# A change to a kernel

A Trainium2 kernel in raw Bass. Each change is traced through the code before it is run; then its result is given, and at the end why.

## The inputs

From the reference program:

~~~python
D_MODEL = 1024
BATCH = 1
SEQ = 512
DEPTH = 1
D_MIX = D_MODEL
D_S5 = D_MIX // 2
S5_GROUP = 16
N_S5_GROUPS = D_S5 // S5_GROUP
S5_STATE = 64
D_GDN = D_MIX - D_S5
GDN_HEAD_DIM = 128
N_GDN_HEADS = D_GDN // GDN_HEAD_DIM
CONV_WIDTH = 4
CHUNK = 64
D_IN = D_S5 + 4 * D_GDN + 2 * N_GDN_HEADS
N_EXPERT_GROUPS = 4
EXPERTS_PER_GROUP = 8
N_EXPERTS = N_EXPERT_GROUPS * EXPERTS_PER_GROUP
TOP_K_IN_GROUP = 2
D_EXPERT = D_MODEL // 4
N_MOD = 6
EPS = 1e-6
DEPTH_2 = 2
N_META = 16
BLOCK = 128
PAD = BLOCK - N_META
D_RNN = D_MODEL
LRU_BLOCKS = 8
LRU_BS = D_RNN // LRU_BLOCKS
LRU_C = 8.0
CONV_A = 4
N_Q_HEADS = 16
N_KV_HEADS = 2
HEAD_DIM = 64
Q_PER_KV = N_Q_HEADS // N_KV_HEADS
WINDOW = 128
Q_DIM = N_Q_HEADS * HEAD_DIM
KV_DIM = N_KV_HEADS * HEAD_DIM
EVEN_IN = 2 * D_RNN + Q_DIM + 2 * KV_DIM
EVEN_MIX = D_RNN + Q_DIM
D_SSM = 2 * D_MODEL
SSD_HEADDIM = 64
SSD_HEADS = D_SSM // SSD_HEADDIM
SSD_GROUPS = 8
SSD_HPG = SSD_HEADS // SSD_GROUPS
SSD_STATE = 128
CONV_C = 4
def setup_inputs(seed=0):
    out = dict(first_inputs(seed))
    for name, value in second_inputs(seed + 1).items():
        if name != "x":
            out[name + "_2"] = value
    return out
def setup_inputs(seed=0):
    import zlib
    import numpy as np
    out = dict(_drawn_inputs(seed))
    spreads = {}
    factors = {'norm1_g': 3.403,
     'lam_re': 64.0,
     'log_step': 101.464,
     's5_b_re': 158.568,
     's5_b_im': 150.832,
     's5_c_re': 167.456,
     's5_c_im': 157.536,
     'w_glu': 2.837,
     'b_glu': 64.0,
     'gdn_norm_g': 3.889,
     'l0_lru_b_a_2': 33.578,
     'l0_lru_b_x_2': 8.0,
     'l0_ffn_conv_b_2': 5.375,
     'l1_ssm_conv_b_2': 7.726,
     'l1_ffn_conv_b_2': 8.0,
     'norm2_g': 6.214,
     'lam_im': 35.304}
    for name, (base, spread) in spreads.items():
        noise = np.random.default_rng([zlib.crc32(name.encode()), seed]).standard_normal(out[name].shape)
        drawn = base * np.exp(spread * noise) if base else spread * noise
        out[name] = jnp.asarray(drawn.astype(out[name].dtype))
    for name, factor in factors.items():
        out[name] = (out[name] * factor).astype(out[name].dtype)
    return out
~~~

## The kernel

This version passes the check below. Parts that the changes do not touch are left out, as marked.

~~~python
from contextlib import ExitStack
import numpy as np
import concourse.bass as bass
from concourse import mybir
F32 = mybir.dt.float32
I32 = mybir.dt.int32
U32 = mybir.dt.uint32
ALU = mybir.AluOpType
# ... lines 9 to 15 stand in the diff
META = 16
T2 = SEQ + META
# ... lines 18 to 20 left out
S5_TILES = 16
HEADS = 4
CHUNKS = SEQ // P
LEVELS = 7
EXPERTS = 32
# ... lines 26 to 44 stand in the diff
Q_HEADS = 16
HEAD = 64
Q_TILES = Q_HEADS * HEAD // P
# ... lines 48 to 50 left out
SSD_H = 32
CH2 = [(0, META)] + [(META + P * i, P) for i in range(4)]
WSLOTS = 4
UNIT = 16 * P
# ... lines 55 to 62 left out
U0, Q0, ENDED, _q = {}, {}, [], 0
for _name, _units, _tiles, _ended in STAGES:
    U0[_name], Q0[_name] = len(ENDED), _q
# ... lines 66 to 68 left out
        ENDED += [("tile_done", 2), ("tile_done", 4)]
        for _m in range(_MOD2 // 2):
            ENDED += [("tile_done", 4 + 2 * (_m + 1)), ("mod_done", _MOD1 + 2 * _m + 1), ("mod_done", _MOD1 + 2 * _m + 2)]
    else:
        ENDED += [("tile_done", _q + _ended(_u)) for _u in range(_units)]
# ... lines 74 to 77 left out
DOWN_K = FF // 2
# ... lines 79 to 86 left out
PCOL, _n = {}, 0
for _name, _w in PARAMS:
    PCOL[_name] = _n
# ... lines 90 to 96 stand in the diff
    _n += _w
NCON = _n
FAR = 1e30
def shape_constants():
    out = np.zeros((P, NCON), np.float32)
    def put(name, a):
        out[:, CCOL[name]:CCOL[name] + a.shape[-1]] = a
# ... lines 104 to 118 left out
    put("dist2", np.concatenate([np.full((P, META), float(P), np.float32), far((dist >= 0) & (dist < P), dist)], 1))
# ... lines 120 to 125 stand in the diff
    with ExitStack() as ctx:
        def sb(name, *shape, dt=F32):
            return ctx.enter_context(nc.sbuf_tensor(name, [P, *shape], dt))
        sems = {}
        def sem(name):
            if name not in sems:
                sems[name] = ctx.enter_context(nc.semaphore(name))
            return sems[name]
        h = sb("h", DT, T2)
        u = sb("u", DT, T2)
        ring = sb("ring", WSLOTS, UNIT)
        par = sb("par", NPAR)
        con = sb("con", NCON)
        sq = sb("sq", 2, T2)
        rs = sb("rs", T2)
        tmp = sb("tmp", 2, T2 + 4)
        mod = sb("mod", 48)
        modg = sb("modg", 2 * DT)
        work = sb("work", WORK)
        ps = ctx.enter_context(nc.psum_tensor("ps", [P, 8, 512], F32))
        def at(off, *shape):
            n = int(np.prod(shape))
            v = work[:, off:off + n]
            if len(shape) == 1:
                return v
            names = " ".join(f"d{i}" for i in range(len(shape)))
            return v.rearrange(f"p ({names}) -> p {names}", **{f"d{i}": s for i, s in enumerate(shape)})
        def pcol(name, i=0, n=1):
            return par[:, PCOL[name] + i:PCOL[name] + i + n]
        def ccol(name, i=0, n=1):
            return con[:, CCOL[name] + i:CCOL[name] + i + n]
        ident, ones, upto, eps = ccol("ident", 0, P), ccol("ones", 0, P), ccol("upto", 0, P), ccol("eps")
        def pair(q, half=0, n=512):
            return ps[:, 2 * (q % 2) + half, 0:n]
        def pair2(q):
            return ps[:, 2 * (q % 2):2 * (q % 2) + 2, 0:HALF]
# ... lines 162 to 168 stand in the diff
        F1 = 12288
        us5 = at(F1, NS5, SEQ)
# ... lines 171 to 178 left out
        tabt = [at(F1 + 9728 + 512 * n, SEQ) for n in range(2)]
        f5 = [at(F1 + 10752 + 512 * n, SEQ) for n in range(2)]
# ... lines 181 to 187 stand in the diff
        beta, gate, csum, gtot, ecs, etail, egt, bcs, sp1, sp2, sp3, sp4 = [
            at(WORK - 64 - 16 * (n + 1), CHUNKS * HEADS) for n in range(12)]
# ... lines 190 to 201 left out
        state = [at(F1 + 16384, HEADS, P), at(6144, HEADS, P)]
# ... lines 203 to 235 stand in the diff
        v_fm = at(13728, T2)
# ... lines 237 to 266 left out
        def _(sp):
            def load_unit(n, slot, waits=True):
                if waits:
                    name, count = ENDED[n - WSLOTS]
                    sp.wait_ge(sem(name), count)
                sp.dma_start(ring[:, slot, :], a["stream"][n]).then_inc(sem(f"unit_loaded{slot}"), 16)
            def stream_first(stage):
                n0, units = U0[stage], dict((s[0], s[1]) for s in STAGES)[stage]
                for n in range(n0, n0 + min(WSLOTS, units)):
                    load_unit(n, n % WSLOTS, n >= WSLOTS)
            def stream_rest(stage):
                n0, units = U0[stage] + WSLOTS, dict((s[0], s[1]) for s in STAGES)[stage] - WSLOTS
                trips = max(units, 0) // WSLOTS
                if trips > 1 and stage != "in1":
                    per = ENDED[n0][1] - ENDED[n0 - WSLOTS][1]
                    with sp.Fori(0, trips) as i:
                        for j in range(WSLOTS):
                            slot = (n0 + j) % WSLOTS
                            sp.wait_ge(sem("tile_done"), i * per + ENDED[n0 + j - WSLOTS][1])
# ... lines 286 to 291 left out
            sp.dma_start(par[:, :], a["params"]).then_inc(sem("inputs_loaded"), 16)
            sp.dma_start(con[:, :], a["consts"]).then_inc(sem("inputs_loaded"), 16)
            sp.dma_start(h[:, :, META:T2], a["x_fm"]).then_inc(sem("inputs_loaded"), 16)
            sp.dma_start(s5w, a["s5"]).then_inc(sem("inputs_loaded"), 16)
# ... lines 296 to 338 stand in the diff
                stream_rest(stage)
            for k in range(DT):
# ... lines 341 to 347 stand in the diff
                pe.wait_ge(sem(f"unit_loaded{n % WSLOTS}"), 16 * (n // WSLOTS + 1))
            def out_tile(q, n, b0, rhs, ncols, free, normed=None):
                pe.wait_ge(sem("tile_read"), free)
                if ncols <= 512:
                    parts = [(0, 0, ncols)]
                else:
                    parts = [(0, 0, ncols // 2), (1, ncols // 2, ncols // 2)]
# ... lines 355 to 361 left out
                m.then_inc(sem("tile_done"), 1)
# ... lines 363 to 371 left out
            pe.wait_ge(sem("inputs_loaded"), INPUTS)
# ... lines 373 to 393 stand in the diff
                n = n0 + t // 2 if t < NS5 else IN1_UNIT[t - NS5]
# ... lines 395 to 404 left out
            def s5_in(j):
# ... lines 406 to 409 left out
                lo = 32 * (j % 4)
# ... lines 411 to 414 left out
            def s5_out(j):
# ... lines 416 to 418 left out
                lo = 32 * (j % 4)
# ... lines 420 to 423 left out
            for j in range(S5_TILES):
                in1(NS5 + j)
                s5_in(j)
                if j == 0:
                    pe.wait_ge(sem("mod_read"), 1)
                mod_unit(MOD2_UNIT[j], 2 * j, 32, 3)
                if j >= 8:
# ... lines 431 to 433 left out
                    pe.matmul(ps[:, 1, 0:SEQ], ones, sq[:, j % 2, 0:SEQ], start=True, stop=True
                              ).then_inc(sem("squares_used"), 1)
# ... lines 436 to 442 stand in the diff
                out_tile(Q0["glu"] + t, U0["glu"], 4 * t, [y5[:, k, :] for k in range(NS5)], SEQ, Q0["glu"] + t + 1)
# ... lines 444 to 450 left out
            for c in range(CHUNKS):
# ... lines 452 to 454 left out
                bank = 4 + 2 * (c % 2)
# ... lines 456 to 459 left out
                m.then_inc(sem("turned"), 1)
# ... lines 461 to 540 left out
                out_tile(Q0["out1"] + t, U0["out1"] + t // 2, 8 * (t % 2), [mix[:, k, :] for k in range(DT)], SEQ,
                         Q0["out1"] + t + 1)
# ... lines 543 to 552 left out
                        pe.wait_ge(sem("xtok_read"), 2 * c + s - 1)
# ... lines 554 to 557 left out
            for c in range(CHUNKS):
                for j in range(c + 1):
                    pe.matmul(ps[:, 1, 32 * c:32 * c + 32], ones if j < c else ccol("strict", 0, P), r32[5][:, j, :],
                              start=(j == 0), stop=(j == c))
# ... lines 562 to 567 stand in the diff
                if s:
# ... lines 569 to 571 left out
                m.then_inc(sem("xt_done"), 1)
            def gate_up(s):
                p = s % 2
                pe.wait_ge(sem("xt_read"), s + 1)
                for n in (2 * s, 2 * s + 1):
# ... lines 577 to 589 stand in the diff
                pe.wait_ge(sem("hidden_ready"), s + 1)
# ... lines 591 to 595 left out
            def down(s):
# ... lines 597 to 603 stand in the diff
                    for k in range(2):
# ... lines 605 to 611 stand in the diff
            gate_up(0)
# ... lines 613 to 620 left out
            pe.wait_ge(sem("moe_ready"), CHUNKS)
# ... lines 622 to 634 left out
                out_tile(q0 + t, n0 + t // 2, 8 * (t % 2), u2, T2, q0 + t + 1, None if t else 3 * DT)
# ... lines 636 to 642 stand in the diff
# ... lines 643 to 660 left out
            ATT = [(c, hp) for c in range(len(CH2)) for hp in range(Q_TILES)]
            def scores(n):
                c, hp = ATT[n]
                lo, cnt = CH2[c]
                if n >= 2:
                    pe.wait_ge(sem("scores_read"), n - 1)
                for e in range(2):
                    rows = slice(64 * e, 64 * e + 64)
# ... lines 669 to 679 left out
            def turn(n):
                c, hp = ATT[n]
# ... lines 682 to 692 left out
            def attend(n):
                c, hp = ATT[n]
                cnt = CH2[c][1]
                pe.wait_ge(sem("prob_turned_read"), n + 1)
# ... lines 697 to 705 stand in the diff
# ... lines 706 to 746 left out
                    m.then_inc(sem("tile_done"), 1)
# ... lines 748 to 830 left out
        def _(act):
# ... lines 832 to 838 left out
            def norm_root(n, ncols, banks=None):
# ... lines 840 to 845 left out
                else:
# ... lines 847 to 863 stand in the diff
# ... lines 864 to 866 left out
                act.activation(rs[:, 0:SEQ], ps[:, 1, 0:SEQ], ACT.Sqrt, bias=eps).then_inc(sem("l2_read"), 1)
            q0 = Q0["in1"]
            for t in range(NS5):
                act.wait_ge(sem("tile_done"), q0 + t + 1)
                act.activation(us5[:, t, :], pair(q0 + t), ACT.Copy).then_inc(sem("tile_read"), 1)
            for j in range(16):
                q = q0 + NS5 + j
                act.wait_ge(sem("tile_done"), q + 1)
# ... lines 875 to 885 left out
                if j >= 8:
                    act.wait_ge(sem("silu_qkv"), j - 7)
                    act.wait_ge(sem("squares_used"), j - 1)
                    act.activation(sq[:, j % 2, 0:SEQ], qkv[:, j - 8, :], ACT.Square).then_inc(sem("squares_ready"), 1)
                    if j > 8:
# ... lines 891 to 897 stand in the diff
            act.wait_ge(sem("softplus_arg"), 1)
            act.activation(sp2, sp2, ACT.Exp).then_inc(sem("softplus_exp"), 1)
            act.wait_ge(sem("softplus_one"), 1)
            act.activation(sp3, sp3, ACT.Ln)
            act.activation(sp4[:, 0:HEADS], pcol("a_log", 0, HEADS), ACT.Exp).then_inc(sem("softplus_ln"), 1)
# ... lines 903 to 906 left out
                act.wait_ge(sem("tile_done"), Q0["glu"] + t + 1)
# ... lines 908 to 939 left out
            for c in range(CHUNKS):
# ... lines 941 to 943 left out
                act.activation(o_gdn[:, :, c * P:(c + 1) * P], ps[:, 6, :].rearrange("p (h n) -> p h n", h=HEADS),
                               ACT.Copy).then_inc(sem("o_read"), 1)
# ... lines 946 to 950 left out
            for c in range(CHUNKS):
                for s in range(2):
# ... lines 953 to 958 stand in the diff
            act.activation(r1[6], r1[6], ACT.Exp).then_inc(sem("choice_exp"), 1)
            def rows_out_of_psum(s):
                act.wait_ge(sem("xt_done"), s + 1)
                if s >= 2:
                    act.wait_ge(sem("gu_done"), s - 1)
                act.activation(xbt[s % 2].rearrange("p k n -> p (k n)").rearrange("p (s n) -> p s n", s=2), ps[:, 2:4, :],
                               ACT.Copy).then_inc(sem("xt_read"), 1)
            def gate_silu(s):
                act.wait_ge(sem("gu_done"), s + 1)
# ... lines 968 to 976 stand in the diff
            for s in range(len(MSTEPS)):
                if s + 1 < len(MSTEPS):
# ... lines 979 to 985 stand in the diff
# ... lines 986 to 991 left out
            def tile_copy(q, out, func=ACT.Copy, scale=1.0):
                act.wait_ge(sem("tile_done"), q + 1)
# ... lines 994 to 1030 left out
            ATT = [(c, hp) for c in range(len(CH2)) for hp in range(Q_TILES)]
# ... lines 1032 to 1062 left out
                    act.wait_ge(sem("tile_done"), q + 1)
# ... lines 1064 to 1074 left out
                            act.wait_ge(sem("tile_done"), i * 4 + (q0 + 2 * j + e + 1))
# ... lines 1076 to 1089 left out
                    act.wait_ge(sem("tile_done"), i * 2 + (q0 + j + 1))
# ... lines 1091 to 1095 left out
                act.wait_ge(sem("tile_done"), t + (q0 + 1))
# ... lines 1097 to 1150 left out
        def _(dve):
            def ts(out, x, s1, s2, op0, op1=None):
                return dve.tensor_scalar(out, x, s1, s2, op0, op1) if op1 is not None else dve.tensor_scalar(out, x, s1, None, op0)
            def tt(out, x, y, op):
                return dve.tensor_tensor(out, x, y, op)
            def stt(out, x, s, y, op0, op1):
                return dve.scalar_tensor_tensor(out=out, in0=x, scalar=s, in1=y, op0=op0, op1=op1)
# ... lines 1158 to 1183 left out
            def log1p_args(x, m, e):
                ts(m, x, 0.0, None, hi_)
# ... lines 1186 to 1200 stand in the diff
            ts(S(2), S(1), INV_2PI, ROUND, mul, add)
# ... lines 1202 to 1210 left out
            dve.drain()
# ... lines 1212 to 1218 stand in the diff
            tt(S(17), li, li, mul)
# ... lines 1220 to 1236 left out
            for n, (p_, q_) in enumerate(((13, 14), (14, 13))):
# ... lines 1238 to 1243 left out
                else:
                    tt(t1, t1, t2, add)
                    dve.drain()
# ... lines 1247 to 1253 stand in the diff
            norm_apply(0, lambda k: modg[:, k:k + 1], lambda k: h[:, k, META:T2], lambda k: u[:, k, 0:SEQ], SEQ,
# ... lines 1255 to 1325 left out
            head_normed(7)
# ... lines 1327 to 1333 stand in the diff
            ch = lambda x: x.rearrange("p (c h) -> p c h", c=CHUNKS)
# ... lines 1335 to 1377 left out
                dve.wait_ge(sem("turned"), c + 1)
# ... lines 1379 to 1392 left out
            dve.wait_ge(sem("turned"), CHUNKS)
# ... lines 1394 to 1399 left out
            for v in range(LEVELS):
                for c in range(CHUNKS):
# ... lines 1402 to 1404 left out
# ... lines 1405 to 1411 stand in the diff
                dve.reciprocal(rs[:, 0:SEQ], rs[:, 0:SEQ])
# ... lines 1413 to 1433 left out
                dve.wait_ge(sem("tile_done"), Q0["out1"] + t + 1)
# ... lines 1435 to 1484 left out
            dve.wait_ge(sem("places_done"), 1)
# ... lines 1486 to 1510 left out
            tt(r32[0], r32[0], e32[0].unsqueeze(1).broadcast_to([P, CHUNKS, EXPERTS]), mul)
# ... lines 1512 to 1517 stand in the diff
            dve.drain()
# ... lines 1519 to 1526 stand in the diff
                    dve.wait_ge(sem("ht_done"), s - 1)
                tt(h_b[:, s % 2, :], silu_b[:, s % 2, :], ps[:, s % 2, D_EXPERT:], mul).then_inc(sem("hidden_ready"), 1)
            def hidden_out_of_psum(s):
                dve.wait_ge(sem("ht_done"), s + 1)
                if s:
                    dve.wait_ge(sem("dn_done"), s)
                dve.tensor_copy(ht_b, ps[:, 4, 0:2 * P].rearrange("p (k n) -> p k n", k=2)).then_inc(sem("ht_read"), 1)
            def rows_ready(s):
                dve.wait_ge(sem("dn_done"), s + 1)
                if s >= 2:
                    dve.wait_ge(sem(f"rows_stored{s % 2}"), 16 * (s // 2))
                dve.tensor_copy(yb[s % 2].rearrange("p (s n) -> p s n", s=2), ps[:, 5:7, :]).then_inc(sem("dn_read"), 1)
# ... lines 1539 to 1560 left out
            dve.drain()
# ... lines 1562 to 1571 stand in the diff
                    ).then_inc(sem("moe_added"), 1)
# ... lines 1573 to 1602 left out
            ATT = [(c, hp) for c in range(len(CH2)) for hp in range(Q_TILES)]
# ... lines 1604 to 1769 left out
        def _(pool):
# ... lines 1771 to 1788 left out
            for v in range(LEVELS):
                mask = ccol("levels", v * P, P).unsqueeze(1).broadcast_to([P, HEADS, P])
                for c in range(CHUNKS):
                    if v == 0:
                        pool.wait_ge(sem("a_ready"), c + 1)
# ... lines 1794 to 1823 stand in the diff
# ... lines 1824 to 1848 left out
    w0 = a["l0_w_in_2"]
    q0 = 2 * LRU * P
    kv = q0 + Q_TILES * P
    kdup = [w0[:, kv + HEAD * h:kv + HEAD * (h + 1)] for h in (0, 0, 1, 1)]
    w0 = np.concatenate([w0[:, :kv], *kdup, w0[:, kv + P:kv + 2 * P]], 1)
# ... lines 1854 to 1856 left out
    parts = [ada[:128], in1[:32], *mixed,
             _blocks(a["w_glu"][0]), _blocks(a["w_out"][0]),
             _pad(_blocks(w0, order0)), _blocks(a["l0_w_out_2"]),
             _blocks(a["l0_ffn_w_up_2"], pairs), _down(a["l0_ffn_w_down_2"]),
             _blocks(np.ascontiguousarray(a["l1_w_in_2"][:, :48 * P])), _blocks(a["l1_w_out_2"]),
             _blocks(a["l1_ffn_w_up_2"], pairs), _down(a["l1_ffn_w_down_2"])]
# ... lines 1863 to 1868 left out
    return np.concatenate([_columns(t) for t in w], 1)
def _params(a):
    pairs = np.array([t for i in range(FF) for t in (i, FF + i)])
    rows = lambda v: np.broadcast_to(np.asarray(v).reshape(1, -1), (P, np.asarray(v).size))
# ... lines 1873 to 1892 left out
    return np.concatenate([values[name] for name, _ in PARAMS], 1)
# ... lines 1894 to 1936 left out
~~~

## The check

Each version is built for the chip and then run in the instruction-level simulator with its race detector on. The run must end, and the outputs must be finite and agree with the reference within bounds. A version can fail by a data race, a semaphore race, a deadlock, NaN or inf, wrong values, a read of memory that it has not written, or a refusal by the build. The simulator fills memory that was never written with NaN and refuses most reads of bytes that still belong to an earlier tile.

## Change 1, to the kernel above

~~~diff
--- before.py
+++ after.py
@@ -9,7 +9,7 @@
 ACT = mybir.ActivationFunctionType
 AX = mybir.AxisListType.X
 P = 128
-WORK = 29990
+WORK = 30720
 D = 1024
 DT = D // P
 SEQ = 512
@@ -26,19 +26,24 @@
 GROUPS = 4
 D_EXPERT = 256
 MROWS = 64
-MSLOTS = 5
 OVER = 16
-MSTEPS = [kind for _ in range(8) for kind in (0, 0, 1)]
-MBASE, MEXPERTS = [], []
+MSTEPS = [0, 0, 0, 0] + 6 * [1, 0, 0] + [1, 1]
+MSLOTS = 6
+MPAIR, MWHICH, MSLOT, MBEFORE, MLOADS = [], [], [], [], []
 for _s, _over in enumerate(MSTEPS):
     _n = MSTEPS[:_s].count(_over)
-    MBASE.append(EXPERTS * MROWS + P * _n if _over else P * _n)
-    MEXPERTS.append((2 * _n, 2 * _n + 1))
-MROWS_ALL = EXPERTS * MROWS + OVER * MROWS
-def moe_slot(n):
-    return n % MSLOTS
-def moe_loads(n):
-    return sum(1 for m in range(n + 1) if m % MSLOTS == n % MSLOTS and not MSTEPS[m // 2])
+    MPAIR.append(EXPERTS // 2 + _n if _over else _n)
+    for _e in range(2):
+        _m = 2 * _n + _e
+        if _over:
+            _slot = 4 + _m % 2 if _m < 14 else _m - 12
+        else:
+            _slot = _m if _m < 6 else (_m - 6) % 4
+        MBEFORE.append(max([_i // 2 for _i, _t in enumerate(MSLOT) if _t == _slot], default=None))
+        MWHICH.append(_m)
+        MSLOT.append(_slot)
+        MLOADS.append(sum(1 for _i, _t in enumerate(MSLOT) if _t == _slot and not MSTEPS[_i // 2]))
+NOWHERE = 4096
 CONV_C = 4
 CONV_F = 3
 LRU = 8
@@ -90,7 +95,8 @@
     _n += _w
 NPAR = _n
 CONSTS = [("ident", P), ("ones", P), ("upto", P), ("levels", LEVELS * P), ("dist1", META + P), ("dist2", META + 2 * P),
-          ("dist0", META), ("strict", P), ("grp_rank", GROUPS), ("exp_rank", EXPERTS), ("row", 1), ("eps", 1), ("ln", 1)]
+          ("dist0", META), ("strict", P), ("grp_rank", GROUPS), ("exp_rank", EXPERTS), ("col", P), ("tok_at", 2 * CHUNKS),
+          ("out_at", 2 * CHUNKS), ("row", 1), ("eps", 1), ("ln", 1)]
 CCOL, _n = {}, 0
 for _name, _w in CONSTS:
     CCOL[_name] = _n
@@ -120,6 +126,10 @@
     put("grp_rank", np.broadcast_to(GROUPS - np.arange(GROUPS, dtype=np.float32), (P, GROUPS)))
     put("exp_rank", np.broadcast_to(EXPERTS - np.arange(EXPERTS, dtype=np.float32), (P, EXPERTS)))
     put("row", i.astype(np.float32))
+    put("col", np.broadcast_to(np.arange(P, dtype=np.float32), (P, P)))
+    token = i + P * (np.arange(2 * CHUNKS) % CHUNKS)[None, :]
+    put("tok_at", (token - NOWHERE).astype(np.float32))
+    put("out_at", (2 * token + np.arange(2 * CHUNKS)[None, :] // CHUNKS - NOWHERE).astype(np.float32))
     put("eps", np.full((P, 1), EPS, np.float32))
     return out
 def program(nc, a):
@@ -162,7 +172,7 @@
         def halves(x):
             return x.rearrange("p (s n) -> p s n", s=2)
         cz = at(0, DT, 63)
-        modrow = at(512, P)[0:32, :]
+        modrow = at(512, P)
         mix = at(0, DT, SEQ)
         z1 = at(4096, HEADS, SEQ)
         qkv = at(6144, 12, SEQ)
@@ -181,7 +191,7 @@
         z5 = [at(F1 + 11776 + 512 * n, SEQ) for n in range(2)]
         p5 = [at(F1 + 12800 + 512 * n, SEQ) for n in range(4)]
         st5 = [[at(F1 + 14848 + 1024 * b + 512 * n, SEQ) for n in range(2)] for b in range(2)]
-        s5s = sb("s5s", 24, S5_TILES)
+        s5s = at(30040, 24, S5_TILES)
         sig = p5[0]
         cbuf = [tmp[:, b, 0:SEQ + 3] for b in range(2)]
         wgate = at(WORK - 64, DT, 8)
@@ -203,33 +213,38 @@
         v_new = at(F1 + 16896, HEADS, P)
         dtmp = tmp[:, 0, 0:SEQ].rearrange("p (h n) -> p h n", h=HEADS)
         egb = tmp[:, 1, 0:SEQ].rearrange("p (h n) -> p h n", h=HEADS)
-        wrouter = sb("wrouter", DT, GROUPS + EXPERTS)
-        zeros = at(F1 + 16896, 512)
-        xtok = ring[:, 0:2, :].rearrange("p s n -> p (s n)").rearrange("p (c n) -> p c n", c=CHUNKS)
-        mw = [at(4096 + 3 * UNIT * n, 3 * UNIT) for n in range(4)]
-        mw.append(ring[:, 0:3, :].rearrange("p s n -> p (s n)"))
+        wrouter = at(29750, DT, GROUPS + EXPERTS)
+        mw = [at(3 * UNIT * n, 3 * UNIT) for n in (1, 2, 3, 0)]
+        mw += [ring[:, 0:3, :].rearrange("p s n -> p (s n)"), at(4 * 3 * UNIT, 3 * UNIT)]
         uf = u[:, :, :].rearrange("p k n -> p (k n)")
         xb = [uf[:, D * p:D * (p + 1)] for p in range(2)]
         xbt = [uf[:, D * (2 + p):D * (3 + p)].rearrange("p (k n) -> p k n", k=DT) for p in range(2)]
-        yb = [at(D * p, D) for p in range(2)]
-        silu_b = at(2048, 2, D_EXPERT)
-        h_b = at(2560, 2, D_EXPERT)
-        ht_b = at(3072, 2, P)
-        ocmp = at(3328, OVER, EXPERTS)
-        R0 = 28672
+        yb = [x.rearrange("p s n -> p (s n)")[:, 0:D] for x in (sq[:, :, :], tmp[:, :, :])]
+        silu_b = ring[:, 3, 0:512].rearrange("p (s n) -> p s n", s=2)
+        h_b = ring[:, 3, 512:1024].rearrange("p (s n) -> p s n", s=2)
+        ht_b = ring[:, 3, 1024:1280].rearrange("p (s n) -> p s n", s=2)
+        slot_row = ring[:, 3, 0:8 * P].rearrange("p (n r) -> p n r", n=2 * CHUNKS)
+        slot_is = ring[:, 3, 1024:1408].rearrange("p (n t s) -> p n t s", n=2 * CHUNKS, t=2)
+        slot_ge = ring[:, 3, 1408:1600].rearrange("p (n s) -> p n s", n=2 * CHUNKS)
+        xtok = at(4 * 3 * UNIT, CHUNKS, D)
+        R0 = 4 * 3 * UNIT + CHUNKS * D
+        ocmp = at(R0 + 1264, OVER, EXPERTS)
         logit = at(R0, CHUNKS, GROUPS + EXPERTS)
         r32 = [at(R0 + 144 + 128 * n, CHUNKS, EXPERTS) for n in range(6)]
         r4 = [at(R0 + 912 + 16 * n, CHUNKS, GROUPS) for n in range(4)]
-        r1 = [at(R0 + 976 + 4 * n, CHUNKS) for n in range(12)]
+        r1 = [rs[:, 64 + 4 * n:64 + 4 * (n + 1)] for n in range(12)]
         e32 = [at(R0 + 1024 + 32 * n, EXPERTS) for n in range(6)]
         slots = at(R0 + 1216, 2 * CHUNKS)
-        slot_id = at(R0 + 1224, 2 * CHUNKS).bitcast(U32)
-        orank = at(R0 + 1232, OVER)
-        over_id = at(R0 + 1248, OVER).bitcast(U32)
-        y1, y2, moe = at(4096, CHUNKS, D), at(8192, CHUNKS, D), at(12288, CHUNKS, D)
-        rows_in = nc.dram_tensor("rows_in", (MROWS_ALL, D), F32).ap()
-        rows_out = nc.dram_tensor("rows_out", (MROWS_ALL, D), F32).ap()
-        wdt = sb("wdt", DT, SSD_H)
+        slot_n = [at(R0 + 1224 + 8 * n, 2 * CHUNKS) for n in range(2)]
+        orank = at(R0 + 1240, OVER)
+        move_f = at(R0 + 864, 2, len(MSTEPS))
+        over_id = rs[:, 0:OVER].bitcast(U32)
+        move = rs[:, 16:16 + 2 * len(MSTEPS)].bitcast(U32).rearrange("p (t s) -> p t s", t=2)
+        moe = at(12288, CHUNKS, D)
+        yk = at(4096, CHUNKS, 2, D)
+        rows_in = nc.dram_tensor("rows_in", (SEQ, D), F32).ap()
+        rows_out = nc.dram_tensor("rows_out", (2 * SEQ, D), F32).ap()
+        wdt = at(29860, DT, SSD_H)
         mix0 = at(0, 2 * LRU, T2)
         q_fm = at(8448, Q_TILES, T2)
         k_fm = at(12672, 2, T2)
@@ -296,43 +311,46 @@
             sp.dma_start(wgate, a["w_gates"].rearrange("p (k n) -> p k n", k=DT)).then_inc(sem("inputs_loaded"), 16)
             sp.dma_start(wrouter[:, :, :], a["w_router"].rearrange("p (k n) -> p k n", k=DT)).then_inc(sem("inputs_loaded"), 16)
             sp.dma_start(h[:, :, 0:META], a["meta_fm"]).then_inc(sem("inputs_loaded"), 16)
-            sp.dma_start(wdt[:, :, :], a["w_dt"].rearrange("p (k n) -> p k n", k=DT)).then_inc(sem("inputs_loaded"), 16)
             stream_first("mod1")
             stream_rest("mod1")
             for stage in ("in1", "glu"):
                 stream_first(stage)
                 stream_rest(stage)
-            sp.wait_ge(sem("zeroed"), 2)
-            sp.dma_start(rows_in.rearrange("(p r) n -> p (r n)", p=P).rearrange("p (m n) -> p m n", n=512),
-                         zeros.unsqueeze(1).broadcast_to([P, MROWS_ALL * D // P // 512, 512])).then_inc(sem("rows_zeroed"), 16)
             stream_first("out1")
+            assert U0["in0"] % WSLOTS == 3
             def load_expert(n):
-                s, kind = n // 2, MSTEPS[n // 2]
-                rows = a["experts"][MEXPERTS[s][n % 2] * P:(MEXPERTS[s][n % 2] + 1) * P, :]
-                slot = moe_slot(n)
-                if n >= MSLOTS:
-                    sp.wait_ge(sem("gu_done"), (n - MSLOTS) // 2 + 1)
+                slot, before = MSLOT[n], MBEFORE[n]
+                rows = a["experts"][MWHICH[n] * P:(MWHICH[n] + 1) * P, :]
+                if before is not None:
+                    sp.wait_ge(sem("gu_done"), before + 1)
                 sp.dma_start(mw[slot][:, 0:2 * UNIT], rows[:, 0:2 * UNIT]).then_inc(sem(f"gu_loaded{slot}"), 16)
-                if n >= MSLOTS:
-                    sp.wait_ge(sem("dn_done"), (n - MSLOTS) // 2 + 1)
+                if before is not None:
+                    sp.wait_ge(sem("dn_done"), before + 1)
                 sp.dma_start(mw[slot][:, 2 * UNIT:], rows[:, 2 * UNIT:]).then_inc(sem(f"dn_loaded{slot}"), 16)
-            def load_rows(s):
-                if s >= 2:
-                    sp.wait_ge(sem("xt_done"), s - 1)
-                sp.dma_start(xb[s % 2], rows_in[MBASE[s]:MBASE[s] + P, :]).then_inc(sem(f"rows_loaded{s % 2}"), 16)
             sp.wait_ge(sem("mix1_ready"), 8)
-            for n in range(4):
+            for n in range(3):
                 load_expert(n)
-            sp.wait_ge(sem("rows_scattered"), 16 * 8)
-            for s in range(len(MSTEPS)):
-                load_rows(s)
-                if s >= 2 and not MSTEPS[s]:
-                    load_expert(2 * s)
-                    load_expert(2 * s + 1)
+            sp.wait_ge(sem("tile_done"), Q0["out1"] + DT)
+            load_expert(3)
+            load_expert(4)
+            sp.wait_ge(sem("xtok_stored"), 16 * CHUNKS)
+            sp.wait_ge(sem("moves_ready"), 2)
+            load_expert(5)
+            for n in range(6, 2 * len(MSTEPS)):
+                if not MSTEPS[n // 2]:
+                    load_expert(n)
             sp.wait_ge(sem("dn_done"), len(MSTEPS) - 1)
-            stream_first("in0")
+            for n in range(U0["in0"] + 1, U0["in0"] + WSLOTS):
+                load_unit(n, n % WSLOTS)
+            for p in range(2):
+                sp.wait_ge(sem(f"rows_stored{p}"), 16 * (len(MSTEPS) // 2))
+            for c in range(CHUNKS):
+                sp.dma_start(yk[:, c, :, :], rows_out[2 * P * c:2 * P * (c + 1), :].rearrange("(p t) n -> p t n", t=2)
+                             ).then_inc(sem(f"result_loaded{c // 2}"), 16)
+            load_unit(U0["in0"], U0["in0"] % WSLOTS)
             sp.wait_ge(sem("moe_added"), DT)
             sp.dma_start(w_lru, a["w_lru"].rearrange("p (m k n) -> p m k n", m=2, k=LRU)).then_inc(sem("lru_loaded"), 16)
+            sp.dma_start(wdt[:, :, :], a["w_dt"].rearrange("p (k n) -> p k n", k=DT)).then_inc(sem("lru_loaded"), 16)
             stream_rest("in0")
             for stage in ("out0", "up0", "down0", "in2", "out2", "up2", "down2"):
                 stream_first(stage)
@@ -341,7 +359,7 @@
                 sp.wait_ge(sem("h_updated"), 3 * DT + k + 1)
                 sp.dma_start(a["out"][:, k, :], h[:, k, META:T2]).then_inc(sem("out_stored"), 16)
             sp.wait_ge(sem("out_stored"), 16 * DT)
-        INPUTS = 16 * 8
+        INPUTS = 16 * 7
         @block.tensor
         def _(pe):
             def unit_wait(n):
@@ -373,21 +391,22 @@
             pe.wait_ge(sem("cz_ready"), 1)
             def mod_unit(n, t0, tiles, bank):
                 unit_wait(n)
-                for t in (t0, t0 + 1):
-                    for k in range(DT):
-                        b = 8 * (t - t0) + k
-                        m = pe.matmul(ps[0:tiles, bank, 0:P], cz[:, k, 31 - t:31 - t + tiles],
-                                      ring[:, n % WSLOTS, b * P:(b + 1) * P], start=(t == 0 and k == 0),
-                                      stop=(t == tiles - 1 and k == DT - 1))
+                row = t0 // 2
+                for kk in range(4):
+                    for odd in range(2):
+                        for half in range(2):
+                            b, quad = 8 * odd + 4 * half + kk, 32 * (2 * odd + half)
+                            m = pe.matmul(ps[quad:quad + 32, bank, 0:P], cz[:, 4 * half + kk, 31 - row:63 - row],
+                                          ring[:, n % WSLOTS, b * P:(b + 1) * P], start=(row == 0 and kk == 0),
+                                          stop=(row == tiles // 2 - 1 and kk == 3), tile_position=(0, quad))
                 m.then_inc(sem("mod_done"), 1)
-            def mod_turned(count, tiles, bank):
+            def mod_turned(count, bank):
                 pe.wait_ge(sem("mod_copied"), count)
-                pe.transpose(ps[:, bank, 256:256 + tiles], modrow[0:tiles, :], ident[0:tiles, 0:tiles]
-                             ).then_inc(sem("mod_turned"), 1)
+                pe.transpose(ps[:, bank, 256:256 + P], modrow, ident).then_inc(sem("mod_turned"), 1)
             norm_sums(0, False)
             for n in range(8):
                 mod_unit(n, 2 * n, 16, 3)
-            mod_turned(1, 16, 3)
+            mod_turned(1, 3)
             q0, n0 = Q0["in1"], U0["in1"]
             u1 = [u[:, k, 0:SEQ] for k in range(DT)]
             def in1(t):
@@ -436,7 +455,7 @@
                 if j:
                     s5_out(j - 1)
             s5_out(S5_TILES - 1)
-            mod_turned(2, 32, 3)
+            mod_turned(2, 3)
             unit_wait(U0["glu"])
             pe.wait_ge(sem("y5_gelu"), NS5)
             for t in range(NS5):
@@ -562,6 +581,11 @@
             for j in range(CHUNKS):
                 m = pe.matmul(ps[:, 1, 128:160], ones, r32[5][:, j, :], start=(j == 0), stop=(j == CHUNKS - 1))
             m.then_inc(sem("places_done"), 1)
+            pe.wait_ge(sem("slots_ready"), 1)
+            for n in range(2 * CHUNKS):
+                m = pe.matmul(ps[:, 7, 0:2 * len(MSTEPS)], slot_row[:, n, :],
+                              slot_is[:, n].rearrange("p t s -> p (t s)"), start=(n == 0), stop=(n == 2 * CHUNKS - 1))
+            m.then_inc(sem("places_done"), 1)
             def rows_turned(s):
                 p = s % 2
                 pe.wait_ge(sem(f"rows_loaded{p}"), 16 * (s // 2 + 1))
@@ -577,13 +601,13 @@
                     if MSTEPS[s]:
                         pe.wait_ge(sem(f"over_loaded{n % 2}"), 16 * (MSTEPS[:s].count(1) + 1))
                     else:
-                        pe.wait_ge(sem(f"gu_loaded{moe_slot(n)}"), 16 * moe_loads(n))
+                        pe.wait_ge(sem(f"gu_loaded{MSLOT[n]}"), 16 * MLOADS[n])
                 if s >= 2:
                     pe.wait_ge(sem("hidden_ready"), s - 1)
                 for k in range(DT):
                     for e in range(2):
                         m = pe.matmul(ps[64 * e:64 * e + 64, p, :], xbt[p][:, k, 64 * e:64 * e + 64],
-                                      mw[moe_slot(2 * s + e)][:, k * 512:(k + 1) * 512],
+                                      mw[MSLOT[2 * s + e]][:, k * 512:(k + 1) * 512],
                                       start=(k == 0), stop=(k == DT - 1), tile_position=(0, 64 * e))
                 m.then_inc(sem("gu_done"), 1)
             def hidden_turned(s):
@@ -597,7 +621,7 @@
                 pe.wait_ge(sem("ht_read"), s + 1)
                 if not MSTEPS[s]:
                     for n in (2 * s, 2 * s + 1):
-                        pe.wait_ge(sem(f"dn_loaded{moe_slot(n)}"), 16 * moe_loads(n))
+                        pe.wait_ge(sem(f"dn_loaded{MSLOT[n]}"), 16 * MLOADS[n])
                 if s:
                     pe.wait_ge(sem("dn_read"), s)
                 for half in range(2):
@@ -605,7 +629,7 @@
                         for e in range(2):
                             w0 = 2 * UNIT + k * D + 512 * half
                             m = pe.matmul(ps[64 * e:64 * e + 64, 5 + half, :], ht_b[:, k, 64 * e:64 * e + 64],
-                                          mw[moe_slot(2 * s + e)][:, w0:w0 + 512],
+                                          mw[MSLOT[2 * s + e]][:, w0:w0 + 512],
                                           start=(k == 0), stop=(k == 1), tile_position=(0, 64 * e))
                 m.then_inc(sem("dn_done"), 1)
             rows_turned(0)
@@ -636,7 +660,7 @@
             def lru_gates(i):
                 pe.wait_ge(sem("lru_conv"), i + 1)
                 if i == 0:
-                    pe.wait_ge(sem("lru_loaded"), 16)
+                    pe.wait_ge(sem("lru_loaded"), 32)
                 if i:
                     pe.wait_ge(sem("lru_sig"), i)
                 for n in range(2):
@@ -697,9 +721,9 @@
                 if n >= 2:
                     pe.wait_ge(sem("attended_read"), n - 1)
                 parts = key_parts(c)
-                for e in range(2):
-                    for i, (_, kn, vc) in enumerate(parts):
-                        kv = hp // 4
+                kv = hp // 4
+                for i, (_, kn, vc) in enumerate(parts):
+                    for e in range(2):
                         m = pe.matmul(ps[64 * e:64 * e + 64, 6 + n % 2, 0:cnt], v_tok[0:kn, vc, 64 * kv:64 * kv + 64],
                                       prob_t[0:kn, n % 2, e, i * P:i * P + cnt], start=(i == 0),
                                       stop=(i == len(parts) - 1), tile_position=(0, 64 * e))
@@ -847,17 +871,17 @@
                     act.activation(rs[:, 0:ncols], ps[:, 6, 0:ncols], ACT.Sqrt, bias=eps, scale=1.0 / D
                                    ).then_inc(sem("root_ready"), 1)
             act.wait_ge(sem("inputs_loaded"), INPUTS)
-            act.wait_ge(sem("zeroed"), 1)
+            act.wait_ge(sem("cz_zeroed"), 1)
             act.activation(cz[:, :, 31], pcol("c", 0, DT), ACT.Silu).then_inc(sem("cz_ready"), 1)
             norm_squares(0, lambda k: h[:, k, META:T2], lambda k: ("inputs_loaded", INPUTS), 0, SEQ)
             norm_root(0, SEQ)
-            act.activation(s5s[:, 0, :], pcol("log_step", 0, 16), ACT.Exp).then_inc(sem("s5_step"), 1)
+            act.activation(s5s[:, 0, :], pcol("log_step", 0, 16), ACT.Exp).then_inc(sem("s5_trig"), 1)
             act.wait_ge(sem("s5_angle"), 1)
             act.activation(s5s[:, 6, :], s5s[:, 5, :], ACT.Exp)
             act.activation(s5s[:, 8, :], s5s[:, 3, :], ACT.Sin)
             act.activation(s5s[:, 7, :], s5s[:, 4, :], ACT.Sin).then_inc(sem("s5_trig"), 1)
             act.wait_ge(sem("mod_done"), 8)
-            act.activation(modrow[0:16, :], ps[0:16, 3, 0:P], ACT.Copy).then_inc(sem("mod_copied"), 1)
+            act.activation(modrow, ps[:, 3, 0:P], ACT.Copy).then_inc(sem("mod_copied"), 1)
             def head_root(i):
                 act.wait_ge(sem("squares_used"), DT + i + 1)
                 if i:
@@ -891,7 +915,7 @@
                         head_root(j - 9)
             head_root(7)
             act.wait_ge(sem("mod_done"), 24)
-            act.activation(modrow, ps[0:32, 3, 0:P], ACT.Copy).then_inc(sem("mod_copied"), 1)
+            act.activation(modrow, ps[:, 3, 0:P], ACT.Copy).then_inc(sem("mod_copied"), 1)
             for t in range(NS5):
                 act.wait_ge(sem("y5_ready"), t + 1)
                 act.activation(y5[:, t, :], y5[:, t, :], ACT.Gelu_apprx_tanh).then_inc(sem("y5_gelu"), 1)
@@ -953,6 +977,8 @@
                     act.wait_ge(sem("xtok_done"), 2 * c + s + 1)
                     act.activation(xtok[:, c, 512 * s:512 * (s + 1)], ps[:, 2 + s, :], ACT.Copy
                                    ).then_inc(sem("xtok_read"), 1)
+                act.wait_ge(sem("xtok_read"), 2 * c + 2)
+                act.dma_start(rows_in[P * c:P * (c + 1), :], xtok[:, c, :]).then_inc(sem("xtok_stored"), 16)
             act.wait_ge(sem("choice_arg"), 1)
             act.activation(r4[1], r4[1], ACT.Exp).then_inc(sem("choice_exp"), 1)
             act.wait_ge(sem("choice_arg"), 2)
@@ -968,9 +994,6 @@
                 if s >= 2:
                     act.wait_ge(sem("hidden_ready"), s - 1)
                 act.activation(silu_b[:, s % 2, :], ps[:, s % 2, 0:D_EXPERT], ACT.Silu).then_inc(sem("silu_ready"), 1)
-            def store_block(s):
-                act.wait_ge(sem("dn_read"), s + 1)
-                act.dma_start(rows_out[MBASE[s]:MBASE[s] + P, :], yb[s % 2]).then_inc(sem(f"rows_stored{s % 2}"), 16)
             rows_out_of_psum(0)
             gate_silu(0)
             rows_out_of_psum(1)
@@ -979,7 +1002,6 @@
                     gate_silu(s + 1)
                 if s + 2 < len(MSTEPS):
                     rows_out_of_psum(s + 2)
-                store_block(s)
             act.wait_ge(sem("softplus_arg"), 2)
             act.activation(lam8[:, 1, :], lam8[:, 1, :], ACT.Exp).then_inc(sem("softplus_exp"), 1)
             act.wait_ge(sem("softplus_one"), 2)
@@ -1186,15 +1208,15 @@
                 ts(e, x, -1.0, None, mul)
                 dve.drain()
                 return tt(e, e, x, lo_)
-            dve.memset(cz, 0.0).then_inc(sem("zeroed"), 1)
-            dve.memset(zeros, 0.0).then_inc(sem("zeroed"), 1)
+            dve.memset(cz, 0.0).then_inc(sem("cz_zeroed"), 1)
+            dve.memset(u[:, :, SEQ:T2], 0.0)
             dve.memset(tmp[:, 0, 0:3], 0.0).then_inc(sem("tile_read"), 1)
             dve.memset(tmp[:, 1, 0:3], 0.0).then_inc(sem("tile_read"), 1)
             dve.drain().then_inc(sem("pads_ready"), 1)
             dve.wait_ge(sem("inputs_loaded"), INPUTS)
             S = lambda n: s5s[:, n, :]
             lr, li = pcol("lam_re", 0, 16), pcol("lam_im", 0, 16)
-            dve.wait_ge(sem("s5_step"), 1)
+            dve.wait_ge(sem("s5_trig"), 1)
             tt(S(5), lr, S(0), mul)
             tt(S(1), li, S(0), mul)
             dve.drain()
@@ -1212,7 +1234,7 @@
             tt(S(4), S(4), S(3), hi_)
             dve.drain()
             ts(S(4), S(4), -1.0, float(np.float32(np.pi / 2)), mul, add).then_inc(sem("s5_angle"), 1)
-            dve.wait_ge(sem("s5_trig"), 1)
+            dve.wait_ge(sem("s5_trig"), 2)
             tt(S(15), S(6), S(7), mul)
             tt(S(10), S(6), S(8), mul)
             tt(S(11), lr, lr, mul)
@@ -1247,7 +1269,13 @@
                     ts(s5ck[1], t1, -1.0, None, mul)
                 dve.drain()
             dve.wait_ge(sem("mod_turned"), 1)
-            tt(mod[:, 0:16], ps[:, 3, 256:272], pcol("b_ada", 0, 16), add).then_inc(sem("mod_read"), 1)
+            def mod_columns(t0, tiles):
+                turned = ps[:, 3, 256:256 + P].rearrange("p (o h r) -> p h r o", o=2, h=2)[:, :, 0:tiles // 2, :]
+                out = mod[:, t0:t0 + tiles].rearrange("p (r o) -> p r o", o=2)
+                tt(out, turned[:, 0], pcol("b_ada", t0, tiles).rearrange("p (r o) -> p r o", o=2), add)
+                dve.drain()
+                tt(out, turned[:, 1], out, add).then_inc(sem("mod_read"), 1)
+            mod_columns(0, 16)
             dve.drain()
             stt(modg[:, 0:DT], mod[:, DT:2 * DT], 1.0, pcol("norm1_g", 0, DT), add, mul)
             dve.drain()
@@ -1327,7 +1355,7 @@
             dve.wait_ge(sem("s5_out_done"), S5_TILES)
             stt(y5[:, 3, :], us5[:, 3, :], pcol("s5_d", 3), ps[:, 7, 0:SEQ], mul, add).then_inc(sem("y5_ready"), 1)
             dve.wait_ge(sem("mod_turned"), 2)
-            tt(mod[:, 16:48], ps[:, 3, 256:288], pcol("b_ada", 16, 32), add).then_inc(sem("mod_read"), 1)
+            mod_columns(16, 32)
             dve.drain()
             stt(modg[:, DT:2 * DT], mod[:, 4 * DT:5 * DT], 1.0, pcol("norm2_g", 0, DT), add, mul)
             ab = ps[:, 3, 384:416].rearrange("p (c h) -> p c h", c=CHUNKS)
@@ -1405,7 +1433,6 @@
                     tt(y_inv[:, c], y_inv[:, c], heads(b + 1), sub).then_inc(sem("inverse_ready"), 1)
                 dve.drain()
             dve.memset(state[0], 0.0).then_inc(sem("state_ready"), 1)
-            dve.wait_ge(sem("rows_zeroed"), 16)
             def out_normed(c):
                 tok = slice(c * P, (c + 1) * P)
                 dve.wait_ge(sem("o_norm_read"), c + 1)
@@ -1512,6 +1539,7 @@
             ts(orank, orank, float(P), ccol("row"), mul, add)
             dve.drain()
             tt(r32[4], r32[2], r32[0], add)
+            dve.tensor_copy(over_id, orank).then_inc(sem("moves_ready"), 1)
             dve.drain()
             tt(r32[0], r32[4], r32[1], mul)
             tt(r32[2], r32[4], r32[3], mul)
@@ -1519,8 +1547,26 @@
             dve.tensor_reduce(slots[:, 0:CHUNKS], r32[0], AX, add)
             dve.tensor_reduce(slots[:, CHUNKS:], r32[2], AX, add)
             dve.drain()
-            dve.tensor_copy(slot_id, slots).then_inc(sem("slots_ready"), 1)
-            dve.tensor_copy(over_id, orank).then_inc(sem("slots_ready"), 1)
+            nst = len(MSTEPS)
+            by_slot = lambda x, n: x.unsqueeze(2).broadcast_to([P, 2 * CHUNKS, n])
+            steps_at = lambda lo, n: ccol("col", lo, n).unsqueeze(1).broadcast_to([P, 2 * CHUNKS, n])
+            ts(slot_n[0], slots, 1.0 / P, None, mul)
+            dve.drain()
+            tt(slot_ge[:, :, 1:nst], by_slot(slot_n[0], nst - 1), steps_at(1, nst - 1), ALU.is_ge)
+            dve.drain()
+            dve.tensor_reduce(slot_n[1], slot_ge[:, :, 1:nst], AX, add)
+            dve.drain()
+            stt(slots, slot_n[1], -float(P), slots, mul, add)
+            tt(slot_ge, by_slot(slot_n[1], nst), steps_at(0, nst), ALU.is_equal)
+            dve.drain()
+            tt(slot_row, by_slot(slots, P), steps_at(0, P), ALU.is_equal)
+            tt(slot_is[:, :, 0, :], slot_ge, by_slot(ccol("tok_at", 0, 2 * CHUNKS), nst), mul)
+            tt(slot_is[:, :, 1, :], slot_ge, by_slot(ccol("out_at", 0, 2 * CHUNKS), nst), mul)
+            dve.drain().then_inc(sem("slots_ready"), 1)
+            dve.wait_ge(sem("places_done"), 2)
+            ts(move_f, ps[:, 7, 0:2 * nst].rearrange("p (t s) -> p t s", t=2), float(NOWHERE), None, add)
+            dve.drain()
+            dve.tensor_copy(move, move_f).then_inc(sem("moves_ready"), 1)
             def hidden(s):
                 dve.wait_ge(sem("silu_ready"), s + 1)
                 if s >= 2:
@@ -1562,10 +1608,10 @@
             ts(L(0), L(2), -8.0, None, mul)
             ts(L(3), L(2), 8.0, None, mul)
             for c in range(CHUNKS):
-                dve.wait_ge(sem("rows_gathered"), 16 * 8)
-                ts(moe[:, c, :], y1[:, c, :], r1[7][:, c:c + 1], None, mul)
-                dve.drain()
-                stt(moe[:, c, :], y2[:, c, :], r1[8][:, c:c + 1], moe[:, c, :], mul, add).then_inc(sem("moe_ready"), 1)
+                dve.wait_ge(sem(f"result_loaded{c // 2}"), 32)
+                ts(moe[:, c, :], yk[:, c, 0, :], r1[7][:, c:c + 1], None, mul)
+                dve.drain()
+                stt(moe[:, c, :], yk[:, c, 1, :], r1[8][:, c:c + 1], moe[:, c, :], mul, add).then_inc(sem("moe_ready"), 1)
             for k in range(DT):
                 dve.wait_ge(sem("moe_turned"), k + 1)
                 stt(h[:, k, META:T2], ps[:, k % 2, :], mod[:, 5 * DT + k:5 * DT + k + 1], h[:, k, META:T2], mul, add
@@ -1794,30 +1840,35 @@
                     else:
                         pool.wait_ge(sem("ax_done"), CHUNKS * (v - 1) + c + 1)
                     pool.tensor_tensor(a_lev[:, c], amat[:, c], mask, ALU.mult).then_inc(sem("level_ready"), 1)
-            pool.wait_ge(sem("slots_ready"), 1)
-            pool.wait_ge(sem("xtok_read"), 8)
-            pool.wait_ge(sem("rows_zeroed"), 16)
-            for n in range(2 * CHUNKS):
-                pool.indirect_dma_start(out=rows_in, out_offset=bass.IndirectOffsetOnAxis(ap=slot_id[:, n:n + 1], axis=0),
-                                        in_=xtok[:, n % CHUNKS, :], in_offset=None).then_inc(sem("rows_scattered"), 16)
-            pool.wait_ge(sem("slots_ready"), 2)
-            pool.wait_ge(sem("rows_scattered"), 16 * 8)
-            for n in range(2 * len(MSTEPS)):
-                if MSTEPS[n // 2]:
-                    if n >= MSLOTS:
-                        pool.wait_ge(sem("gu_done"), (n - MSLOTS) // 2 + 1)
-                        pool.wait_ge(sem("dn_done"), (n - MSLOTS) // 2 + 1)
-                    o = MEXPERTS[n // 2][n % 2]
-                    pool.indirect_dma_start(out=mw[moe_slot(n)], out_offset=None, in_=a["experts"],
-                                            in_offset=bass.IndirectOffsetOnAxis(ap=over_id[:, o:o + 1], axis=0),
-                                            bounds_check=EXPERTS * P - 1, oob_is_err=False
-                                            ).then_inc(sem(f"over_loaded{n % 2}"), 16)
-            pool.wait_ge(sem("rows_stored0"), 16 * (len(MSTEPS) // 2))
-            pool.wait_ge(sem("rows_stored1"), 16 * (len(MSTEPS) // 2))
-            for n in range(2 * CHUNKS):
-                pool.indirect_dma_start(out=(y1 if n < CHUNKS else y2)[:, n % CHUNKS, :], out_offset=None, in_=rows_out,
-                                        in_offset=bass.IndirectOffsetOnAxis(ap=slot_id[:, n:n + 1], axis=0)
-                                        ).then_inc(sem("rows_gathered"), 16)
+            def gather_rows(s):
+                pool.indirect_dma_start(out=xb[s % 2], out_offset=None, in_=rows_in,
+                                        in_offset=bass.IndirectOffsetOnAxis(ap=move[:, 0, MPAIR[s]:MPAIR[s] + 1], axis=0),
+                                        bounds_check=SEQ - 1, oob_is_err=False).then_inc(sem(f"rows_loaded{s % 2}"), 16)
+            def gather_expert(n):
+                o = MWHICH[n]
+                pool.indirect_dma_start(out=mw[MSLOT[n]], out_offset=None, in_=a["experts"],
+                                        in_offset=bass.IndirectOffsetOnAxis(ap=over_id[:, o:o + 1], axis=0),
+                                        bounds_check=EXPERTS * P - 1, oob_is_err=False
+                                        ).then_inc(sem(f"over_loaded{n % 2}"), 16)
+            def scatter_rows(s):
+                pool.indirect_dma_start(out=rows_out, in_=yb[s % 2], in_offset=None,
+                                        out_offset=bass.IndirectOffsetOnAxis(ap=move[:, 1, MPAIR[s]:MPAIR[s] + 1], axis=0),
+                                        bounds_check=2 * SEQ - 1, oob_is_err=False).then_inc(sem(f"rows_stored{s % 2}"), 16)
+            pool.wait_ge(sem("moves_ready"), 1)
+            pool.wait_ge(sem("moves_ready"), 2)
+            pool.wait_ge(sem("xtok_stored"), 16 * CHUNKS)
+            gather_rows(0)
+            gather_rows(1)
+            for s in range(len(MSTEPS)):
+                if s + 2 < len(MSTEPS):
+                    pool.wait_ge(sem("xt_done"), s + 1)
+                    gather_rows(s + 2)
+                    if MSTEPS[s + 2]:
+                        pool.wait_ge(sem("dn_done"), MBEFORE[2 * s + 4] + 1)
+                        gather_expert(2 * s + 4)
+                        gather_expert(2 * s + 5)
+                pool.wait_ge(sem("dn_read"), s + 1)
+                scatter_rows(s)
             for n in range(len(CH2) * SSD_G):
                 c, g = n // SSD_G, n % SSD_G
                 (lo, cnt), b = CH2[c], n % 2
~~~

### Trace

1. Hunks in order.
 - `WORK` 29990 to 30720. `MSTEPS` becomes 24 steps, with six weight slots and tables `MPAIR, MWHICH, MSLOT, MBEFORE, MLOADS`.
 - Constants `col`, `tok_at`, `out_at` are added.
 - `modrow` gets 128 partitions. `s5s`, `wrouter`, `wdt` move into `work`.
 - `mw`, `yb`, `silu_b`, `h_b`, `ht_b`, `xtok`, `r1`, `over_id` and the new `move` are re-placed. `rows_in`/`rows_out` shrink to 512/1024 rows.
 - SP: zero fill and row loads are dropped; results come by plain DMA on `result_loaded{0,1}`; `wdt` loads on `lru_loaded`. `INPUTS` is 16*7.
 - PE: `mod_unit` in four column tiles of bank 3; a slot matmul into bank 7; `attend` loops swapped.
 - ACT: `s5_step` merged into `s5_trig`; stores of `xtok`.
 - DVE: `u` tail memset, `mod_columns`, one-hot slot tables.
 - Pool: gathers, expert gathers and scatters on `rows_loaded`, `over_loaded`, `rows_stored`.

2. Space. `work` grows 730*4 = 2920 bytes and `con` 144*4 = 576. Removed are `s5s` 1536, `wrouter` 1152 and `wdt` 1024. The net is -216 bytes, so space closes.

3. Layout inside `work`. `wrouter` is 29750..30038, `s5s` 30040..30424, the twelve small tiles 30464..30656, `wgate` 30656..30720. `v_new` ends at 29696. `R0` = 24576+4096 = 28672, and `ocmp` is 29936..30448; it covers part of `wrouter`, but it is overflow scratch, made after the routing that the logits feed. `move_f` (R0+864..912) lies on the tail of `r32[5]`; its write waits `places_done` 2, after the matmuls that read `r32[5]`. `wdt` (29860..30116) is loaded after `moe_added`. Some later buffers are in left-out lines.

4. Mod columns. A unit writes row `t0//2` of quadrants 2*odd+half. Each quadrant starts only at row 0, kk 0. The Trainium skill (PSUM) says a first matmul clears its bank only on the quadrants written, so the four groups are independent. Row 15 uses `cz` 16:48, within 63. After the transpose the column is 64*odd+32*half+row, exactly what `"p (o h r) -> p h r o"` reads. The two halves are added with a drain between. `modrow` is 512..640, above `cz` (0..504). Columns 256:384 stop where `ab` begins at 384. Closed. In `attend`, e=0 and e=1 lie in different quadrants, so the interleaved starts do not clear each other, and the last matmul still carries the increment.

5. `s5_trig`: ACT increments for the step, then after `s5_angle`, which DVE makes only after waiting for 1. Waits of 1 and 2 are ordered. `INPUTS` counts seven loads, since only `wdt` left that semaphore. Closed.

6. Slot arithmetic. Slots run 0..3071. The comparison with 1..23 counts floor(slot/128), and the remainder is the row. The matmul sums token-4096 at one (row, step); adding 4096 gives the token, or 4096 for an empty row, beyond bounds 511 and 1023. `out_at` gives 2*token+k, matching `"(p t) n -> p t n"`. `slot_row`, `slot_is`, `slot_ge` end at column 1600 of ring slot 3, whose out1 tile is consumed before routing. Each dependent DVE pair has a drain. Closed.

7. Unwritten memory. A gather with an index out of bounds leaves `xb` as it was. `xb` spans columns 512:528 of `u` rows, and `dve.memset(u[:, :, SEQ:T2], 0.0)` fills them. Overflow weights land in slots that already hold loaded experts. `yb[1]` destroys the zero pads in `tmp`, but `dtmp` and `egb` already took those columns. Closed as far as printed.

8. `rs`: `over_id` 0..16, `move` 16..64, `r1` 64..112. The next root needs `h` after `moe_added`, after DVE has read `r1[7]` and `r1[8]`. Closed.

9. Weight slots by hand. Step 0: 0,1. Step 1: 2,3. Step 2: 4,5. Step 3: 0,1. Step 4 (overflow): 4,5, before = 2. Step 5: 2,3. Step 19 (overflow): 4,5. Step 20: 2,3. Step 21: 0,1. Step 22 (overflow): 4,5, before = 19. Step 23 (overflow): m = 14,15 give 2,3, before = 20. No slot is overwritten early. Slot 5 covers `xtok` and the routing scratch; SP waits `xtok_stored` 64 and `moves_ready` 2 first. Ring slots 0..2 are reloaded after `dn_done` 23 (step 22 finished), slot 3 and `yk` after all 24 scatters.

10. Deadlock? At s=2 Pool waits `dn_done` 3 before `scatter_rows(2)`; `down(2)` needs `dn_read` 2, and the step-2 copy into `yb[0]` needs scatter 0, already issued. At s=20 it waits 20, at s=21 it waits 21; both come from earlier steps. No cycle appears in the printed lines.

11. Shared DMA semaphores. `rows_loaded{p}`: gather s+2 follows `xt_done` s+1, so gather s was consumed. `rows_stored{p}`: DVE waits for scatter s before the copy at s+2. `gu_loaded`/`dn_loaded`: the slot's previous use must end first. `result_loaded` and `xtok_stored` are waited at full totals.

12. `over_loaded{n%2}`: can two gathers be in flight on it? Overflow steps 4, 7, ..., 19 are three apart, and each new gather waits `dn_done` of the previous overflow step, because both use slots 4,5. Step 22 waits 20, so step 19 is finished. Step 23 breaks the pattern: it sits next to step 22 and uses slots 2,3, so its wait is `MBEFORE[46] + 1` = 21, which is step 20 only.

13. Pool order at the end. s=20: gather 44 adds to `over_loaded0`, gather 45 to `over_loaded1`, then wait `dn_read` 21 and scatter 20. s=21: wait `xt_done` 22, gather rows 23, wait `dn_done` 21, then gathers 46 and 47 on the same two semaphores. These waits speak of steps 20 and 21, and none shows that PE passed its wait for gather 44.

14. PE's wait for step 22 is `16 * (MSTEPS[:s].count(1) + 1)` = 16*7 = 112. Six earlier loads give 96, gather 44 brings 16, gather 46 another 16. With both in flight 112 can be reached by a mixture, before slot 4 is whole. The Trainium skill (DMA) warns of exactly this for two DMAs sharing one semaphore, and says the same queue does not order completion.

15. Could PE's program order save it? PE lines between `gate_up(0)` and the `moe_ready` wait are left out. Only `gate_up(22)` preceding `down(20)` would put the 112 wait before `dn_done` 21. ACT works one step ahead (`gate_silu(s + 1)`, `rows_out_of_psum(s + 2)`), which suits `gate_up(s+1)` before `down(s)`; `gate_up(22)` would then come after `down(20)`. No printed line orders it earlier.

16. Weighing. Layout, slot arithmetic and the mod columns close. The one fault found is the pair of adjacent overflow steps 22 and 23 sharing `over_loaded0/1`. It exists whatever the data, since the waits alone decide it. Stale weights would be a consequence, but the wait met by different increments is the first thing to report. The forecast is a semaphore race, with some doubt from the left-out PE loop.

Verdict before the run: it fails with a semaphore race (chance of passing: 32 in 100).

### Result

The version failed with a semaphore race.

~~~text
SemaphoreRace: PE (I-3345) waits for semaphore $188 over_loaded0 >= 112, which can be met by Pool (I-13837) (incremented it to 112) and also by Pool (I-13852) (incremented it to 128): on hardware the wait may pass after either.
~~~

## Trying a fix

Steps 12 to 14 found it: PE's wait for `over_loaded0` >= 112 is step 22's; Pool's increment to 112 is gather 44's, that to 128 gather 46's. Steps 22 and 23 need separate semaphores. Splitting by slot group keeps the early gather and adds no semaphore.

~~~diff
--- before.py
+++ after.py
@@ -600,5 +600,5 @@
                 for n in (2 * s, 2 * s + 1):
                     if MSTEPS[s]:
-                        pe.wait_ge(sem(f"over_loaded{n % 2}"), 16 * (MSTEPS[:s].count(1) + 1))
+                        pe.wait_ge(sem(f"over_loaded{MSLOT[n] // 4}"), 32 * (MSLOT[:n + 1].count(MSLOT[n]) - MLOADS[n]))
                     else:
                         pe.wait_ge(sem(f"gu_loaded{MSLOT[n]}"), 16 * MLOADS[n])
@@ -1850,5 +1850,5 @@
                                         in_offset=bass.IndirectOffsetOnAxis(ap=over_id[:, o:o + 1], axis=0),
                                         bounds_check=EXPERTS * P - 1, oob_is_err=False
-                                        ).then_inc(sem(f"over_loaded{n % 2}"), 16)
+                                        ).then_inc(sem(f"over_loaded{MSLOT[n] // 4}"), 16)
             def scatter_rows(s):
                 pool.indirect_dma_start(out=rows_out, in_=yb[s % 2], in_offset=None,
~~~

Slots 4 and 5 now count on `over_loaded1`, slots 2 and 3 on `over_loaded0`. Both gathers of a step share one semaphore, but PE waits for their full total: 32 at step 4, 224 at step 22, and 32 at step 23. Reuse of `over_loaded1` follows the earlier step's `dn_done`. No semaphore or memory is added. The main risk is a second fault in this large change, perhaps in left-out lines, hidden by the first. Chance of passing: 70 in 100.

The patched version passed the check.

The run confirms that the reported race is gone and that none hid behind it in the simulator; the patched version was not run on a chip. The patch cures the fault. Both edits act together, and neither was tested alone. Separate semaphores were not the only possible cure: a Pool wait for gathers 44 and 45 to land before gathers 46 and 47 would also order the increments, but it would give up their overlap. Pool gains no wait, so gathers 46 and 47 may still overlap 44 and 45. PE already waited for both gathers before the matmuls of a step, so no overlap is given up.

## Why change 1 failed

The rule is the Trainium skill's (DMA): with two DMAs in flight on one semaphore, a wait can pass before the first has fully landed. A chip could therefore read stale weights in step 22 (not run).

Before the change the semaphores were the same, but overflow steps stood three apart, and `(n - MSLOTS) // 2 + 1` made the even gather of step s wait until step s-3, the previous overflow step, was done.

The trace in hindsight. Steps 12 to 14 decided it and hold. Step 15 rested on PE lines that are left out and took their order from ACT's pattern; the message settles that doubt, since the checker found no ordering between PE's wait and the second gather. Steps 3, 7 and 10 also rest partly on lines left out. The pass of the patched version closes the layout and index doubts for the simulator only.

To carry over. When a schedule change places two users of one DMA semaphore next to each other, look for a wait that counts only the first. Such a wait is safe if the second DMA is ordered after the first has landed or after that wait; a wait for the full total of both, as for the two gathers of one step in the patch, needs no such order. A buffer-reuse wait is sure to give the order while both use the same buffer; with different buffers, check that it covers the step that waited for the first DMA.
